# A change to a kernel

A Trainium2 kernel in Tile. Each change is traced through the code before it is run; then its result is given, and at the end why.

## The inputs

From the reference program:

~~~python
D_MODEL = 1024
BATCH = 1
SEQ = 512
DEPTH = 2
GRID_W = 64
CTX_LEN = 256
HEAD_DIM = 64
MIX_WIDTH = 1024
N_MOD = 9
FFN_HIDDEN = 2816
NORM_EPS = 1e-6
FOURIER_GROUPS = 4
FOURIER_WIDTH = FOURIER_GROUPS * HEAD_DIM
GLA_HEADS = 6
GLA_DK = 64
GLA_DV = 128
GLA_GATE_RANK = 16
GLA_TAU = 16.0
GLA_CHUNK = 64
CONV_GROUPS = 4
CONV_WIDTH = CONV_GROUPS * HEAD_DIM
CONV_TAPS = 3
DIFF_HEADS = 6
DIFF_DV = 2 * HEAD_DIM
Q_BLOCK = 128
ROPE_THETA = 10000.0
ROPE_AXIS_DIM = HEAD_DIM // 2
N_EVEN = (DEPTH + 1) // 2
N_ODD = DEPTH // 2
EVEN_SPLITS = (FOURIER_WIDTH, GLA_HEADS * GLA_DK, GLA_HEADS * GLA_DK, GLA_HEADS * GLA_DV, GLA_HEADS * GLA_DV, GLA_GATE_RANK, GLA_GATE_RANK)
EVEN_IN = sum(EVEN_SPLITS)
ODD_SPLITS = (CONV_WIDTH, CONV_WIDTH, CONV_WIDTH, DIFF_HEADS * 2 * HEAD_DIM, DIFF_HEADS * 2 * HEAD_DIM, DIFF_HEADS * DIFF_DV)
ODD_IN = sum(ODD_SPLITS)
kernel_name = 'hybrid_fnet_gla_shortconv_diffattn_prefix_dit'
~~~

The reference program's inputs, by name, type and shape:

~~~text
x: float32 [1, 512, 1024]
c: float32 [1, 1024]
ctx: float32 [1, 256, 1024]
c_ctx: float32 [1024]
ada_w: float32 [2, 1024, 9216]
ada_b: float32 [2, 9216]
norm_ffn1: float32 [2, 1024]
norm_mix: float32 [2, 1024]
norm_ffn2: float32 [2, 1024]
ffn1_w_in: float32 [2, 1024, 5632]
ffn1_w_out: float32 [2, 2816, 1024]
ffn2_w_in: float32 [2, 1024, 5632]
ffn2_w_out: float32 [2, 2816, 1024]
mix_w_out: float32 [2, 1024, 1024]
even_w_in: float32 [1, 1024, 2592]
gla_gate_w: float32 [1, 2, 16, 384]
gla_gate_b: float32 [1, 2, 384]
gla_norm: float32 [1, 128]
odd_w_in: float32 [1, 1024, 3072]
conv_w: float32 [1, 3, 256]
conv_b: float32 [1, 256]
lambda_q1: float32 [1, 64]
lambda_k1: float32 [1, 64]
lambda_q2: float32 [1, 64]
lambda_k2: float32 [1, 64]
diff_norm: float32 [1, 128]
final_norm: float32 [1024]
~~~

## The kernel

This version passes the check below. Parts that the changes do not touch are left out, as marked.

~~~python
import math
from contextlib import ExitStack
import numpy as np
import concourse.bass as bass
import concourse.tile as tile
from concourse import mybir
from concourse.masks import make_identity
from concourse._compat import with_exitstack
F32 = mybir.dt.float32
F32R = mybir.dt.float32r
I32 = mybir.dt.int32
U8 = mybir.dt.uint8
# ... lines 13 to 16 left out
P = 128
D = 1024
KD = 8
SEQ = 512
CTX = 256
TOK = SEQ + CTX
HID = 2816
NJ = HID // P
NMOD = 72
EPS = 1e-6
GRID_W = 64
GLA_HEADS = 6
DIFF_HEADS = 6
LAM_INIT = 0.8 - 0.6 * math.exp(-0.3 * 1)
# ... lines 31 to 36 stand in the diff
EARLY_E = [(0, 0, 0, 2), (0, 2, 0, 2), (0, 4, 0, 2), (1, 0, 1, 1), (1, 1, 1, 1)]
EARLY_O = [(0, 0, 0, 2), (0, 2, 0, 2), (0, 4, 0, 2)]
NSPLIT = 3
CORE0 = 4
ADAP = 4
FIRST_W = [[0, 1], [2, 3], [], [], [], [], [], []]
FIRST_DMA = "s0 h0 w0 w1 s1 w2 w3 s2 h2 s3 s4 h4 s5 h6 s6 s7 x0 s8 s9 s10 s11 s12 s13 s14 s15"
FIRST_W0 = []
FIRST_ORDER = lambda x: x
FIRST_N = [(0, 0, 0), (0, 1, 1)] + [(0, 1, 2)] * 6 + [(0, 1, 1)] * 4 + [(0, 1, 0)] * 3 + [(0, 99, 0)]
FIRST_POOL = ()
WARMK = [0, 14, 4] + [0] * 13
H2 = [(SEQ, TOK), (0, SEQ)]
STATE_STEPS = [x for c0, c1 in zip([8, 9, 10, 11, 0, 1, 2, 3, 4, 5, 6], [9, 10, 11, 0, 1, 2, 3, 4, 5, 6, 7])
               for x in ((0, c0, c1), (1, (c0 < 8) * 7 + (c0 >= 8) * 19 - c0, (c0 < 8) * 7 + (c0 >= 8) * 19 - c0 - 1))]
ODD_STRETCH = 0.55
# ... lines 53 to 73 stand in the diff
            n.scale(self.l, self.gsc, hf, m)
    def done(self, hf):
        n = self.net
        n.exp_ln_tables()
        w = hf[1] - hf[0]
        acc = n.acc[hf][:, :w]
        if self.defer:
            n.rstd(acc, w, D, n.tmpt(w), n.R[:, hf[0]:hf[1]])
        else:
            n.modulate(self.l, self.gsh, self.gsc, hf, n.rstd(acc, w, D, n.tmpt(w)), range(KD))
class Final:
    def __init__(self, net):
        self.net = net
# ... lines 87 to 89 left out
    def done(self, hf):
        self.net.final(hf)
class Net:
    def __init__(self, ctx, tc, a, out):
        self.ctx, self.tc, self.nc, self.a, self.out = ctx, tc, tc.nc, a, out
        self.uid = 0
        self.tmpw = 512
        self.turn = 1
        self.pin = False
    def nm(self, s):
        self.uid += 1
        return f"{s}_{self.uid}"
    def mmt(self, which=None):
        if which is None:
            self.turn ^= 1
            which = self.turn if self.both else 0
        return self.pss[which].tile([P, 512], F32, tag=f"mm{which}", name=self.nm("mm"))
    def psum(self, es, *bufs, norm=None):
        self.pss = [self.ps0] + [es.enter_context(self.tc.tile_pool(name=self.nm(f"ps{i}"), bufs=b, space=bass.MemoryType.PSUM))
# ... lines 109 to 116 left out
    def split(self, hi, lo, src):
        self.nc.scalar.activation(hi, src, AF.Copy)
        self.nc.vector.tensor_tensor(lo, src, hi.bitcast(F32), op=ALU.subtract)
    def load_w(self, src, n):
        return self.split_w(self.load_raw(src, n), n)
    def load_raw(self, src, n):
        raw = self.wraw.tile([P, n * P], F32, tag="w", name=self.nm("wr"))
        if len(src.shape) == 3:
            self.nc.sync.dma_start(raw.rearrange("p (m c) -> p m c", m=src.shape[0]), src.rearrange("m p c -> p m c"))
        else:
            self.nc.sync.dma_start(raw, src)
        return raw
    def split_w(self, raw, n):
        hi = self.wsp.tile([P, n, P], F32R, tag="wh", name=self.nm("wh"))
        lo = self.wsp.tile([P, n, P], F32R, tag="wl", name=self.nm("wl"))
        rv = raw.rearrange("p (k c) -> p k c", c=P)
        self.nc.scalar.activation(hi, rv, AF.Copy)
        self.wl_engine.tensor_tensor(lo, rv, hi.bitcast(F32), op=ALU.subtract)
        return hi, lo
    def mm(self, *a, **k):
        i = self.nc.tensor.matmul(*a, **k)
        if self.pin:
            self.tc.keep_in_program_order(i)
# ... lines 140 to 145 left out
    def run(gen):
        while True:
            try:
                next(gen)
            except StopIteration as e:
                return e.value
    def weave(self, core, filler, stretch):
        self.pin = True
# ... lines 154 to 171 left out
        self.pin, self.both = False, True
# ... lines 173 to 175 left out
    def alternate(*gens):
        gens = list(gens)
        waiting = 0
        while gens:
            g = gens.pop(0)
            for c in g:
                if c is None:
                    gens.append(g)
# ... lines 184 to 190 left out
                if c == 0:
                    gens.append(g)
                    break
    @staticmethod
    def take(gen, cost):
        while cost > 0:
            c = next(gen, None)
            if c is None:
# ... lines 199 to 209 stand in the diff
            self.mm3(ps, (w[0][:, k, :], w[1][:, k, :]),
                     (acts[k][0][:, t0:t1], acts[k][1][:, t0:t1]), start and k == 0, stop and k == n - 1)
            yield (t1 - t0) / 800
    def project(self, which, w, m, hf, c):
        if self.pending:
            self.pending[0] -= 1
            if self.pending[0] < 0:
                self.norm_late()
        t0, t1 = hf
        n = t1 - t0
        ps = self.mmt(which)[:m]
        w = tuple(x[:, :, :m] for x in w) if m < P else w
        a0 = self.acol(t0)
        if not self.defer or c is not None:
            yield from self.chain(ps[:, :n], w, self.A, a0, a0 + n)
            self.norm_late(hf)
            return ps[:, :n], c
        before = a0 == self.scol + 2
        a0 = min(a0, self.scol)
        yield from self.chain(ps[:, :n + 2], w, self.A, a0, a0 + n + 2)
        self.norm_late(hf)
        c = self.cpool.tile([P, 2], F32, tag="c", name=self.nm("c"), bufs=6)[:m]
        o = 0 if before else n
        with self.evac():
            self.nc.vector.tensor_copy(c, ps[:, o:o + 2])
        return ps[:, 2 * before:2 * before + n], c
    def norm_late(self, hf=None):
        if self.pending:
            _, late, last = self.pending
# ... lines 239 to 242 left out
        return self.tc.high_priority(offset=200000 if self.pin else 0)
    def acol(self, t):
        return t + 2 * (t >= self.scol)
    def scaled(self, dst, ps, hf):
        with self.evac():
            self.nc.vector.tensor_tensor(dst, ps, self.R[:ps.shape[0], hf[0]:hf[1]], op=ALU.mult)
    def hv(self, k, t0, t1):
        return self.hlat[:, k, t0:t1] if t0 < SEQ else self.hctx[:, k, t0 - SEQ:t1 - SEQ]
    def setup(self):
        ctx, tc, nc, a = self.ctx, self.tc, self.nc, self.a
        PS = bass.MemoryType.PSUM
        self.cp = ctx.enter_context(tc.tile_pool(name="cp", bufs=1))
        self.wraw = ctx.enter_context(tc.tile_pool(name="wraw", bufs=3))
        self.wsp = ctx.enter_context(tc.tile_pool(name="wsp", bufs=4))
        self.apool = ctx.enter_context(tc.tile_pool(name="apool", bufs=1))
        self.cpool = self.apool
        self.ps0 = ctx.enter_context(tc.tile_pool(name="ps0", bufs=3, space=PS))
        self.defer = False
        self.scol = SEQ
        self.wl_engine = nc.vector
        cp = self.cp
        self.hlat = cp.tile([P, KD, SEQ], F32, name="hlat")
        self.ctx_es = ExitStack()
# ... lines 266 to 272 stand in the diff
        self.gains = cp.tile([P, 7, KD], F32, name="gains")
        self.adab = cp.tile([P, 2, NMOD], F32, name="adab")
        self.mods = [cp.tile([P, 2, NMOD], F32, name=f"mod{l}") for l in range(2)]
    def load_inputs(self, sp):
        nc, a = self.nc, self.a
        self.cs = sp.tile([P, KD, 32], F32, name="cs")
        nc.vector.memset(self.cs, 0.0)
        nc.sync.dma_start(self.cs[:, :, 0:2], a["condT"])
# ... lines 281 to 283 left out
        for x in FIRST_DMA.split():
            n = int(x[1:])
            if x[0] == "s":
                w = self.wn[n] = self.adap.tile([P, KD, P], F32, tag="ada", name=self.nm("wn"))
                nc.sync.dma_start(w, a["ada0"][n // KD, n % KD])
            elif x[0] == "w":
                self.first_raw[n] = self.load_raw(a["ffn1_in"][0, n // 2 + NJ * (n % 2)], KD)
# ... lines 291 to 294 left out
    def first_norm(self, es, sp, halves):
        nc, a = self.nc, self.a
        pp = es.enter_context(self.tc.tile_pool(name="spp", bufs=1, space=bass.MemoryType.PSUM))
        cs = self.cs
        ctx, lat = halves
# ... lines 300 to 304 left out
        def sums(g, kk):
# ... lines 306 to 313 left out
            self.tc.keep_in_program_order(nc.scalar.activation(row, ps, AF.Copy))
            return row
        def columns(g, kk, row):
            pt = pp.tile([P, P], F32, tag="b", name=self.nm("spb"))
            self.tc.keep_in_program_order(nc.tensor.transpose(pt, row, self.ident))
            m = sp.tile([P, 2], F32, tag="m", name=self.nm("m"), bufs=2)
            nc.vector.tensor_reduce(m, pt.rearrange("p (b s) -> p s b", b=4)[:, 0:2, :], axis=AX.X, op=ALU.add)
            if g == 0:
                nc.vector.tensor_scalar(self.mods[0][:, :, 8 * SC1 + kk], m, b1[:, kk:kk + 1],
                                        self.gains[:, 0, kk:kk + 1], op0=ALU.add, op1=ALU.mult)
            else:
                nc.vector.tensor_scalar(self.mods[0][:, :, 8 * SH1 + kk], m,
                                        self.adab[:, 0, 8 * SH1 + kk:8 * SH1 + kk + 1], None, op0=ALU.add)
        self.exp_ln_tables()
        e = sp.tile([P, KD, 2], F32, name="e")
        x = cs[:, :, 0:2]
        nc.scalar.activation(e, x, AF.Exp, scale=-1.0)
        nc.vector.tensor_scalar(e, e, 1.0, None, op0=ALU.add)
        nc.vector.reciprocal(e, e)
# ... lines 333 to 339 stand in the diff
        todo = [(k, j) for k in range(KD) for j in range(4)]
        todo.sort(key=FIRST_ORDER)
        def products(n, kk):
            for k, j in [x for x in todo if x[0] < kk and x[1] < len(ws)][:n]:
                todo.remove((k, j))
                self.mm3(pss[j], tuple(w[:, k, :] for w in ws[j]), tuple(x[:, :SEQ] for x in self.A[k]),
                         (k, j) in first, not any(x[1] == j for x in todo))
        first = {(min(k for k, jj in todo if jj == j), j) for j in range(4)}
        acc = {}
        def square(k, hf):
            w = hf[1] - hf[0]
            sq = self.tmpt(w)
            hv = self.hv(k, *hf)
            if k % 2 == 0:
                nc.scalar.activation(sq, hv, AF.Square)
            else:
                nc.vector.tensor_tensor(sq, hv, hv, op=ALU.mult)
            if hf in acc:
                nc.gpsimd.tensor_tensor(acc[hf], acc[hf], sq, op=ALU.add)
            else:
                acc[hf] = sq
        def split(js):
            for j in js:
                self.wl_engine = nc.gpsimd if j in FIRST_POOL else nc.vector
                ws.append(self.split_w(self.first_raw[j], KD))
        self.pin = True
        split(FIRST_W0)
        for kk in range(KD):
# ... lines 368 to 371 left out
            self.scale(0, SC1, lat, kk)
            split(FIRST_W[kk])
            products(FIRST_N[kk][2], kk)
            square(kk, lat)
        for kk in range(KD):
            row = sums(1, kk)
            products(FIRST_N[8 + kk][1], KD)
            columns(1, kk, row)
            self.shift(0, SH1, kk, 2)
            self.scale(0, SC1, ctx, kk)
            products(FIRST_N[8 + kk][2], KD)
            square(kk, ctx)
# ... lines 384 to 390 stand in the diff
        return [ws[0:2], ws[2:4]], [pss[0:2], pss[2:4]]
    def load_cond(self):
        nc, a = self.nc, self.a
        raw = self.wraw.tile([P, 1024], F32, tag="w", name=self.nm("craw"))
        for s in range(2):
            if s:
                raw = self.wraw.tile([P, 1024], F32, tag="w", name=self.nm("craw"))
            nc.sync.dma_start(raw, a["cond"][s:s + 1, :].to_broadcast([P, 1024]))
            self.tc.keep_in_program_order(nc.scalar.activation(self.cond[:, s, :], raw, AF.Silu))
    def mod_tile(self, l, n, streams):
# ... lines 401 to 403 left out
        for s in range(streams):
            junk = self.adaj.tile([P, 1024], mybir.dt.bfloat16, tag="junk", name=self.nm("junk"))
            self.tc.keep_in_program_order(
                nc.vector.scalar_tensor_tensor(junk, w, 1.0, self.cond[:, s, :], op0=ALU.mult, op1=ALU.mult,
                                               accum_out=self.mods[l][:, s, n:n + 1]))
    def mod_finish(self, l, g, streams):
        nc = self.nc
        for s in range(streams):
            m = self.mods[l][:, s, 8 * g:8 * g + 8]
            nc.vector.tensor_tensor(m, m, self.adab[:, l, 8 * g:8 * g + 8], op=ALU.add)
            if g in (SC1, SCM, SC2):
                gi = 3 * l + (SC1, SCM, SC2).index(g)
# ... lines 416 to 418 left out
    def mod_steps(self, items):
        steps = []
        for l, g, st in items:
            for i in range(8):
                def f(l=l, g=g, st=st, i=i):
                    self.mod_tile(l, 8 * g + i, st)
                    if i == 7:
                        self.mod_finish(l, g, st)
                steps.append(f)
        return steps
    @staticmethod
    def segs(t0, t1):
        r = []
        if t0 < SEQ:
            r.append((t0, min(t1, SEQ), 0))
        if t1 > SEQ:
            r.append((max(t0, SEQ), t1, 1))
        return r
    def norm_acc(self, k, hf, late=False):
        nc = self.nc
        t0, t1 = hf
        w = t1 - t0
        if k == 0:
            acc = self.R[:, t0:t1] if late else self.tmp.tile([P, self.tmpw], F32, tag="t", name=self.nm("nacc"))
            nc.scalar.activation(acc[:, :w], self.hv(k, t0, t1), AF.Square)
            self.acc[hf] = acc
        else:
            acc = self.acc[hf]
# ... lines 447 to 455 left out
    def rstd(self, acc, w, n, r, out=None, engine=None):
        nc = self.nc
        ps = self.psn()[:, :w]
        parts = acc if isinstance(acc, list) else [acc]
        for i, p in enumerate(parts):
            self.mm(ps, self.ones, p, start=i == 0, stop=i == len(parts) - 1)
        v = parts[0]
        if not engine:
            nc.scalar.activation(v, ps, AF.Identity, scale=1.0 / n, bias=self.eps)
        nc.scalar.activation(r, ps, AF.Ln, scale=1.0 / n, bias=self.eps)
        if engine:
            engine.tensor_scalar(v, ps, 1.0 / n, EPS, op0=ALU.mult, op1=ALU.add)
        nc.scalar.activation(r, r, AF.Exp, scale=-0.5)
        nc.vector.tensor_tensor(v, v, r, op=ALU.mult)
        nc.vector.scalar_tensor_tensor(v, v, -0.5, r, op0=ALU.mult, op1=ALU.mult)
        out = r if out is None else out
        nc.vector.scalar_tensor_tensor(out, v, 1.5, r, op0=ALU.add, op1=ALU.mult)
        return out
    def tmpt(self, w):
        return self.tmp.tile([P, self.tmpw], F32, tag="t", name=self.nm("t"))[:, :w]
    def exp_ln_tables(self):
        self.tc.keep_in_program_order(self.nc.scalar.preload_act_table_set("natural_log_exp_and_others"))
    def modulate(self, l, gsh, gsc, hf, r, ks):
        nc = self.nc
        t0, t1 = hf
        for k in ks:
            hi, lo = self.A[k]
            for s0, s1, st in self.segs(t0, t1):
                G = self.mods[l][:, st, 8 * gsc + k:8 * gsc + k + 1]
                S = self.mods[l][:, st, 8 * gsh + k:8 * gsh + k + 1]
                n = s1 - s0
                t = self.tmp.tile([P, self.tmpw], F32, tag="t", name=self.nm("nt"))[:, :n]
                nc.vector.scalar_tensor_tensor(t, self.hv(k, s0, s1), G, r[:, s0 - t0:s1 - t0],
                                               op0=ALU.mult, op1=ALU.mult)
                a0 = self.acol(s0)
                nc.scalar.activation(hi[:, a0:a0 + n], t, AF.Identity, bias=S)
                nc.vector.scalar_tensor_tensor(lo[:, a0:a0 + n], t, S, hi[:, a0:a0 + n].bitcast(F32),
# ... lines 493 to 502 stand in the diff
        nc = self.nc
        hi, lo = self.A[k]
        for s0, s1, st in self.segs(*hf):
            G = self.mods[l][:, st, 8 * gsc + k:8 * gsc + k + 1]
            a = slice(self.acol(s0), self.acol(s0) + s1 - s0)
            nc.scalar.activation(hi[:, a], self.hv(k, s0, s1), AF.Copy, scale=G)
# ... lines 509 to 516 stand in the diff
        def unit(m, w, hf, ps=None):
            t0, t1 = hf
            if ps is None:
                ps = self.mmt()
                yield from self.chain(ps[:, :t1 - t0], w, acts, t0, t1)
            for s0, s1, st in self.segs(t0, t1):
                gate = self.mods[l][:, st, 8 * g + m:8 * g + m + 1]
                hv = self.hv(m, s0, s1)
                with self.evac() if self.pin else self.tc.high_priority(offset=2000 if last else 0):
                    nc.vector.scalar_tensor_tensor(hv, ps[:, s0 - t0:s1 - t0], gate, hv, op0=ALU.mult, op1=ALU.add)
            if last:
                last.chunk(m, hf)
                self.norm_acc(m, hf, hf is halves[-1] and not isinstance(last, Final))
            yield 0
        if last:
            self.exp_ln_tables()
        per = 2 if 2 * n <= KD else 1
        src = self.a[w_out][l][:, :, c0 * P:(c0 + n) * P]
        load = lambda m: self.load_w(src[m:m + per] if per > 1 else src[m], n * per)
# ... lines 536 to 545 left out
        ws = [self.split_w(raws.pop(0), n * per) for _ in range(NSPLIT)]
        pss = {}
        for i, hf in enumerate(halves):
            if ready and i == 0:
                for j, m, which, ms in early:
                    ps = self.mmt(which)
                    w = halves[j][1] - halves[j][0]
                    for o in range(ms):
                        pss[j, m + o] = ps[:, o * w:o * w + w], m, ms
                        yield from self.chain(pss[j, m + o][0], part(ws[m // 2], m % 2 + o), acts, *halves[j],
# ... lines 556 to 558 left out
            for m in range(8):
                if i and m == last.lag:
                    last.done(halves[i - 1])
                ps, m0, ms = pss.get((i, m), (None, 0, 0))
                for o in range(ms if m == m0 else 0):
                    yield from self.chain(pss[i, m + o][0], part(ws[m // 2], m % 2 + o), acts, *hf, [n - 1],
                                          stop=o == ms - 1)
                yield from unit(m, part(ws[m // 2], m % 2), hf, ps)
                if raws:
                    ws.append(self.split_w(raws.pop(0), n * per))
        if isinstance(last, Final):
# ... lines 570 to 575 stand in the diff
        done = 0
        W = halves[-1][1]
        for gi, grp in enumerate(FFN_GROUPS):
            hid = []
            todo = list(grp)
# ... lines 581 to 613 stand in the diff
                    self.load_cond()
                while done < upto:
                    mods[done]()
                    done += 1
            self.run(self.out_phase(l, gate, w_out, grp[0], hid, halves,
                                    last if gi == len(FFN_GROUPS) - 1 else None))
    def even_mixer(self, halves, last):
        nc, a = self.nc, self.a
        ew = a["even_w"]
        def proj(tiles, evac, first=False):
            ws = [self.load_w(ew[i], KD) for i in tiles]
            order = [(i, hf) for hf in halves for i in range(len(ws))] if first else \
                    [(i, hf) for i in range(len(ws)) for hf in halves]
            c = [None] * len(ws)
            for i, hf in order:
                ps, c[i] = yield from self.project(0, ws[i], 96 if tiles[i] == 14 else P, hf, c[i])
                evac(i, ps, c[i][:, int(hf[0] >= SEQ):][:, :1], hf)
        with ExitStack() as es:
            pool = lambda name, bufs: es.enter_context(self.tc.tile_pool(name=name, bufs=bufs))
            self.psum(es, 4)
            self.both = False
            self.tmp = pool("e_tmp", 3)
            yp = pool("e_y", 4)
            cp = pool("e_c", 1)
            Y = []
            def new_y():
                Y.append((yp.tile([P, TOK], F32R, tag="yh", name=self.nm("yh")),
                          yp.tile([P, TOK], F32R, tag="yl", name=self.nm("yl"))))
# ... lines 642 to 649 stand in the diff
            m32 = self.tmp.tile([P, self.tmpw], I32, tag="t", name=self.nm("m32"))[:, :256]
            nc.gpsimd.dma_start(m32, a["att_mask"].rearrange("p d t -> p (d t)"))
            nc.vector.tensor_copy(mask.rearrange("p d t -> p (d t)"), m32)
            smask = cp.tile([P, 384], BF16, name="smask")
            m32 = self.tmp.tile([P, self.tmpw], F32, tag="t", name=self.nm("m32"))[:, :384]
            nc.gpsimd.dma_start(m32, a["scan_mask"])
            nc.vector.tensor_copy(smask, m32)
            qk = {}
            qkp = pool("e_qk", 1)
            def pair_tiles():
                return [[qkp.tile([P, TOK], F32, tag=t, name=self.nm(t), bufs=b) for _ in range(2)]
                        for t, b in (("q2", 3), ("k2", 2))]
            def evac_to(dst, ps, c, hf):
                d = dst[:ps.shape[0], hf[0]:hf[1]]
                self.scaled(d, ps, hf)
                nc.scalar.activation(d, d, AF.Identity, bias=c)
            def pair_evac(dst, ps, c, hf):
                d0, d1 = (x[:, hf[0]:hf[1]] for x in dst)
                self.scaled(d0, ps, hf)
# ... lines 669 to 675 left out
            with ExitStack() as es2:
# ... lines 677 to 697 left out
                def ev(i, ps, c, hf):
                    if i < 2:
                        hi, lo = (x[:, hf[0]:hf[1]] for x in zf[i])
# ... lines 701 to 731 left out
                for t0, t1, nt, tabs in ((0, SEQ, 4, "dft512"), (SEQ, TOK, 2, "dft256")):
# ... lines 733 to 751 left out
                    pss = [self.mmt(1)[:, :n] for _ in range(2)]
# ... lines 753 to 766 left out
            S = hp1.tile([P, 12, P], F32, name="gS")
            nc.vector.memset(S[0:64, 8, :], 0.0)
            nc.vector.memset(S[64:128, 11, :], 0.0)
            intra, states, gated, done, heads = set(), set(), set(), set(), {}
            def gate(h):
# ... lines 772 to 815 left out
            def prep(h):
                if h in (2, 4):
                    yield from pair(h)
                if h == 1:
                    yield from output_gate(0)
                b = yield from gate(h)
                if h > 1:
                    yield from output_gate(h - 1)
                while h and h - 1 not in intra:
                    yield None
                d = decay(h, b)
                while h and h - 1 not in states:
                    yield None
                v = yield from values(h)
                heads[h] = d + (v,)
# ... lines 831 to 844 left out
            def core(h):
                qd, kd, kk, EL, vt = heads[h]
                hip = lambda: self.tc.high_priority(offset=100000)
# ... lines 848 to 855 left out
                with hip():
                    A = hp1.tile([P, TOK], F32, tag="At", name=self.nm("At"))
                    nc.gpsimd.memset(A, 0.0)
                for c in (3, 0):
                    cols = slice(c * P, (c + 3) * P)
                    with hip():
                        pss = [self.mmt(1)[:, :384] for d in range(2)]
# ... lines 863 to 928 left out
            def out(ks, *a):
                return self.out_phase(0, GM, "mix_out", ks[0], [Y[k] for k in ks], halves, *a)
# ... lines 931 to 954 left out
    def odd_mixer(self, halves, last):
# ... lines 956 to 965 left out
        with ExitStack() as es:
# ... lines 967 to 975 left out
            def new_y(pos):
                Y[pos] = (yp.tile([P, SEQ], F32R, tag="yh", name=self.nm("yh")),
# ... lines 978 to 1003 left out
            def head_proj(h):
                qr = p1.tile([P, SEQ], F32, tag="qr", name=self.nm("qr"))
                kr = p1.tile([P, TOK], F32, tag="kr", name=self.nm("kr"))
                ws = [self.load_w(ow[i + h], KD) for i in (12, 6)]
                CT, LT, (L1, L0) = (SEQ, TOK), (0, SEQ), LAT
                lo, up = slice(0, 64), slice(64, 128)
                B = lambda ap: ap.bitcast(F32)
                def project(w, jobs, dst, rot=None):
                    c = None
                    for hf in jobs:
                        t0, t1 = hf
                        ps, c = yield from self.project(0, w, P, hf, c)
                        if rot is not None and t0 < SEQ:
                            if t0 or t1 == SEQ:
                                x = self.tmpt(SEQ)
                            d = x[:, t0:t1]
                        else:
                            d = dst[:, t0:t1]
                        self.scaled(d, ps, hf)
                        nc.scalar.activation(d, d, AF.Identity, bias=c[:, int(t0 >= SEQ):][:, :1])
                        if rot is not None and t0 == 0:
                            rotary(rot, x)
                        yield 0
# ... lines 1027 to 1049 left out
                v = (p2.tile([P, TOK], F32R, tag="vh", name=self.nm("vh")),
                     p2.tile([P, TOK], F32R, tag="vl", name=self.nm("vl")))
# ... lines 1052 to 1055 left out
            hip = lambda: self.tc.high_priority(offset=100000)
# ... lines 1057 to 1065 left out
            def score_bank():
                return self.pss[2].tile([P, 2, 512], F32, tag="sc", name=self.nm("sc"))
# ... lines 1068 to 1096 left out
            def turn(h, qi, es_):
# ... lines 1098 to 1101 left out
                if qi % 2 == 0:
                    cur["at"] = (p1.tile([P, 6, 256], F32R, tag="ath", name=self.nm("ath")),
                                 p1.tile([P, 6, 256], F32R, tag="atl", name=self.nm("atl")))
# ... lines 1105 to 1134 left out
            def out(ks, *a):
                return self.out_phase(1, GM, "mix_out", ks[0], [Y[k] for k in ks], halves if a[0] else [(0, SEQ)], *a)
# ... lines 1137 to 1160 left out
            def cores():
                yield 5
                for h in range(6):
                    for qi in range(4):
                        es_ = []
                        yield lambda: h in heads and heads[h][1][qi // 2] is not None
                        first, then = scores(h, qi, es_), turn(*prev.pop()) if prev else iter(())
# ... lines 1168 to 1181 left out
            def fill():
# ... lines 1183 to 1193 left out
                while 7 not in Y:
                    yield None
                yield from out((4, 5, 6, 7), last, lambda hf: ((5, 1) in turned if hf[0] else (5, 3) in scored), EARLY_O)
            self.run(head_proj(0))
            self.weave(cores(), fill(), ODD_STRETCH)
    def final(self, hf):
        nc = self.nc
        t0, t1 = hf
        w = t1 - t0
        r = self.rstd(self.sums(hf), w, D, self.tmpt(w), engine=nc.vector)
        out = self.out.rearrange("(k p) t -> p k t", p=P)
        for k in range(KD):
            hv = self.hv(k, t0, t1)
            g = self.gains[:, 6, k:k + 1]
            if k in FINAL_POOL:
                nc.scalar.activation(hv, hv, AF.Copy, scale=g)
                nc.gpsimd.tensor_tensor(hv, hv, r, op=ALU.mult)
            else:
# ... lines 1212 to 1222 stand in the diff
            self.adaj = pool("adaj", 1)
            self.cond = pool("condp", 1).tile([P, 2, 1024], F32, name=self.nm("cond"))
            fn()
    def build(self):
        ctx, tc = self.ctx, self.tc
        self.setup()
        self.acc, self.lastsq = {}, {}
        self.pending = None
        self.keep_last = False
        self.acc_engine = self.nc.gpsimd
# ... lines 1233 to 1240 stand in the diff
                self.load_inputs(sp)
# ... lines 1242 to 1262 stand in the diff
        self.wl_engine = self.nc.gpsimd
        self.odd_mixer(HL, norm_to(1, SH2, SC2))
        self.wl_engine = self.nc.vector
        if stop < 6:
            return
        self.keep_last, self.acc_engine = True, self.nc.gpsimd
        self.ffn_scope(lambda: self.ffn(1, "ffn2_in", "ffn2_out", G2, HL, [], Final(self)))
@with_exitstack
def kernel_body(ctx: ExitStack, tc: tile.TileContext, a: dict, out: bass.AP):
    Net(ctx, tc, a, out).build()
def _consts():
    f = np.float32
    c = {}
    def dft(n, scale):
        k = np.outer(np.arange(n), np.arange(n)) % n
        ang = 2 * np.pi * k / n
        return np.cos(ang) * scale, np.sin(ang) * scale
# ... lines 1280 to 1354 left out
~~~

## The check

Each version is built for the chip and then run in the instruction-level simulator with its race detector on. The run must end, and the outputs must be finite and agree with the reference within bounds. A version can fail by a data race, a semaphore race, a deadlock, NaN or inf, wrong values, a read of memory that it has not written, or a refusal by the build. The simulator fills memory that was never written with NaN and refuses most reads of bytes that still belong to an earlier tile. Tile gives a tile its slot at its first write; tiles of one tag take their slots in the order in which the code first writes them, while other ready work may be reordered; a deadlock over slots is found when the kernel is built. The race detector takes semaphore waits and drains, with what follows from them, as order. Queue order serves between TensorE's matmuls and transposes, except in the row-tile case below; on another engine it does not order a compute instruction's write after an earlier compute instruction's read, whatever the distance. It also counts as data races, when nothing orders them, two engines on one PSUM bank and 32-partition quadrant, reads included; two matmuls from different row tiles of one tiling mode into one bank and quadrant; and two Pool instructions in which different Q7 cores both read or both write the same 16 partitions, the cores being counted from each operand's start partition. A wait on an engine's compute instruction covers its earlier compute instructions. Most reads of SBUF or PSUM bytes last written under another tensor's name are refused, padding included.

## Change 1, to the kernel above

~~~diff
--- before.py
+++ after.py
@@ -31,6 +31,7 @@
 EVEN_STRETCH = 1.2
 WARM = 10
 R1 = 7
+HIP = 300
 R2 = 5
 FINAL_POOL = (1, 3, 5)
 LATE = 3
@@ -53,21 +54,26 @@
 HEAD_POS = [0, 1, 3, 4, 5, 7]
 CONV_POS = [2, 6]
 FFN_GROUPS = [range(0, 6), range(6, 12), range(12, 18), range(18, 22)]
+FAST_GROUPS = [range(2, 6), range(6, 10), range(10, 14), range(14, 18), range(18, 22)]
+HALF = (TOK + 4) // 2
 SH1, SC1, G1, SHM, SCM, GM, SH2, SC2, G2 = range(9)
 class Normed:
     lag = 3
-    def __init__(self, net, l, gsh, gsc, defer):
+    def __init__(self, net, l, gsh, gsc, defer, scol=None):
         self.net, self.l, self.gsh, self.gsc, self.defer = net, l, gsh, gsc, defer
+        self.scol = scol
         self.new = True
     def chunk(self, m, hf):
         n = self.net
         if self.new:
             self.new = False
             n.defer = self.defer
-            n.scol = SEQ if hf[0] >= SEQ else 0
+            n.scol = self.scol or (SEQ if hf[0] >= SEQ else 0)
             n.new_acts()
             if self.defer:
-                n.R = n.apool.tile([P, TOK], F32, tag="R", name=n.nm("R"))
+                n.R = n.apool.tile([P, TOK + 4], F32, tag="R", name=n.nm("R"))
+                if self.scol:
+                    n.nc.gpsimd.memset(n.R[:, TOK:], 1.0)
                 for k in range(KD):
                     n.shift(self.l, self.gsh, k, 2 if hf[0] >= SEQ else 1)
         if self.defer:
@@ -199,11 +205,11 @@
                 return
             cost -= c
             yield c
-    def mm3(self, ps, w, rhs, start, stop):
+    def mm3(self, ps, w, rhs, start, stop, more=False):
         mm = self.mm
-        mm(ps, w[0], rhs[0], start=start, stop=False)
-        mm(ps, w[0], rhs[1], start=False, stop=False)
-        mm(ps, w[1], rhs[0], start=False, stop=stop)
+        mm(ps, w[0], rhs[0], start=start, stop=False, skip_group_check=more)
+        mm(ps, w[0], rhs[1], start=False, stop=False, skip_group_check=more)
+        mm(ps, w[1], rhs[0], start=False, stop=stop, skip_group_check=more)
     def chain(self, ps, w, acts, t0, t1, ks=None, start=True, stop=True):
         n = len(acts)
         for k in ks or range(n):
@@ -266,7 +272,8 @@
         self.hctx = self.ctx_es.enter_context(tc.tile_pool(name="hcp", bufs=1)).tile([P, KD, CTX], F32, name="hctx")
         self.ones = cp.tile([P, P], F32, name="ones")
         nc.vector.memset(self.ones, 1.0)
-        self.eps = cp.tile([P, 1], F32, name="eps")
+        eps = cp.tile([P, 2], F32, name="eps")
+        self.eps, self.gnorm = eps[:, 0:1], eps[:, 1:2]
         nc.vector.memset(self.eps, EPS)
         self.ident = cp.tile([P, P], F32, name="ident")
         make_identity(nc, self.ident)
@@ -333,7 +340,7 @@
         nc.vector.tensor_tensor(x, x, e, op=ALU.mult)
         self.defer = True
         self.new_acts()
-        self.R = self.apool.tile([P, TOK], F32, tag="R", name=self.nm("R"))
+        self.R = self.apool.tile([P, TOK + 4], F32, tag="R", name=self.nm("R"))
         self.wl_engine = nc.gpsimd
         ws = []
         pss = [self.mmt(i) for i in (0, 0, 0, 1)]
@@ -384,7 +391,7 @@
             if kk == R1:
                 self.rstd(acc[lat], SEQ, D, self.tmpt(SEQ), self.R[:, :SEQ])
         assert not todo
-        self.rstd(acc[ctx], CTX, D, self.tmpt(CTX), self.R[:, SEQ:])
+        self.rstd(acc[ctx], CTX, D, self.tmpt(CTX), self.R[:, SEQ:TOK])
         self.tc.keep_in_program_order(self.nc.scalar.preload_act_table_set("silu_and_others"))
         self.pin = False
         self.wl_engine = nc.vector
@@ -493,10 +500,14 @@
                                                op0=ALU.add, op1=ALU.subtract)
     def shift(self, l, gsh, k, streams):
         nc = self.nc
-        hi, lo = (x[:, self.scol:self.scol + 2] for x in self.A[k])
+        n = 4 if self.scol == TOK else 2
+        hi, lo = (x[:, self.scol:self.scol + n] for x in self.A[k])
         S = self.mods[l][:, 0:streams, 8 * gsh + k]
         if streams == 1:
             S = S.to_broadcast([P, 2])
+        if n == 4:
+            S = S.unsqueeze(1).to_broadcast([P, 2, 2])
+            hi, lo = (x.rearrange("p (a b) -> p a b", b=2) for x in (hi, lo))
         nc.scalar.activation(hi, S, AF.Copy)
         nc.vector.tensor_tensor(lo, S, hi.bitcast(F32), op=ALU.subtract)
     def scale(self, l, gsc, hf, k):
@@ -509,8 +520,8 @@
             nc.vector.scalar_tensor_tensor(lo[:, a], self.hv(k, s0, s1), G, hi[:, a].bitcast(F32),
                                            op0=ALU.mult, op1=ALU.subtract)
     def new_acts(self):
-        self.A = [(self.apool.tile([P, TOK + 2], F32R, tag=f"ah{k}", name=self.nm("ah")),
-                   self.apool.tile([P, TOK + 2], F32R, tag=f"al{k}", name=self.nm("al"))) for k in range(KD)]
+        self.A = [(self.apool.tile([P, TOK + 4], F32R, tag=f"ah{k}", name=self.nm("ah")),
+                   self.apool.tile([P, TOK + 4], F32R, tag=f"al{k}", name=self.nm("al"))) for k in range(KD)]
     def out_phase(self, l, g, w_out, c0, acts, halves, last, ready=None, early=()):
         nc = self.nc
         n = len(acts)
@@ -570,6 +581,184 @@
             last.done(halves[-1])
         else:
             self.pending = [LATE, halves[-1], last]
+    def hidden(self, l, w_in, batch, halves, first=None):
+        nc, a = self.nc, self.a
+        if first:
+            ws, pss = first
+        else:
+            ws = [(self.load_w(a[w_in][l, j], KD), self.load_w(a[w_in][l, NJ + j], KD)) for j in batch]
+        hs = []
+        for j in batch:
+            hs.append((self.hidp.tile([P, TOK], F32R, tag="hh", name=self.nm("hh")),
+                       self.hidp.tile([P, TOK], F32R, tag="hl", name=self.nm("hl"))))
+        cs = [[None, None] for _ in batch]
+        n = len(batch)
+        for i, hf in [(i, hf) for i in range(n) for hf in halves] if first else [(i, hf) for hf in halves for i in range(n)]:
+            (wg, wu), (hh, hl), c = ws[i], hs[i], cs[i]
+            t0, t1 = hf
+            st = int(t0 >= SEQ)
+            if first and t0 == 0:
+                pg, pu = pss[i]
+            else:
+                which = 1 if first else None
+                pg, c[0] = self.run(self.project(which, wg, P, hf, c[0]))
+                pu, c[1] = self.run(self.project(which, wu, P, hf, c[1]))
+            sg, su = self.tmpt(t1 - t0), self.tmpt(t1 - t0)
+            self.scaled(sg, pg, hf)
+            nc.scalar.activation(sg, sg, AF.Silu, bias=c[0][:, st:st + 1])
+            self.scaled(su, pu, hf)
+            nc.vector.scalar_tensor_tensor(sg, su, c[1][:, st:st + 1], sg, op0=ALU.add, op1=ALU.mult)
+            self.split(hh[:, t0:t1], hl[:, t0:t1], sg)
+        return hs
+    def sums_of_acts(self, l, gsh, gsc, tp):
+        nc = self.nc
+        TA, T3 = [], []
+        for kp in range(4):
+            b = []
+            for k in (kp, kp + 4):
+                x = self.sg.tile([P, 1024], F32, tag="sg", name=self.nm("bt"))[:, :TOK + 4]
+                for c0, c1, st in self.segs(0, TOK):
+                    nc.scalar.activation(x[:, c0:c1], self.hv(k, c0, c1), AF.Copy,
+                                         scale=self.mods[l][:, st, 8 * gsc + k:8 * gsc + k + 1])
+                S = self.mods[l][:, 0:2, 8 * gsh + k].unsqueeze(1).to_broadcast([P, 2, 2])
+                nc.scalar.activation(x[:, TOK:].rearrange("p (a b) -> p a b", b=2), S, AF.Copy)
+                b += [x[:, :HALF], x[:, HALF:]]
+            t = self.tmpt(TOK + 4)
+            t1, t2 = t[:, :HALF], t[:, HALF:]
+            nc.vector.tensor_tensor(t1, b[0], b[1], op=ALU.subtract)
+            nc.vector.scalar_tensor_tensor(t2, t1, -1.0, b[3], op0=ALU.mult, op1=ALU.subtract)
+            TA.append(tuple(tp.tile([P, TOK + 4], F32R, name=self.nm(n)) for n in ("tah", "tal")))
+            self.split(*TA[-1], t)
+            u = self.tmpt(TOK + 4)
+            t3, t4 = u[:, :HALF], u[:, HALF:]
+            nc.vector.tensor_tensor(t3, b[3], b[1], op=ALU.subtract)
+            nc.vector.scalar_tensor_tensor(t4, t2, -1.0, b[2], op0=ALU.mult, op1=ALU.subtract)
+            T3.append(tuple(tp.tile([P, HALF], F32R, name=self.nm(n)) for n in ("t3h", "t3l")))
+            self.split(*T3[-1], t3)
+            self.split(*(x[:, HALF:] for x in self.A[kp]), t4)
+        lo, hi = slice(0, HALF), slice(HALF, 2 * HALF)
+        cut = lambda x, c: tuple(y[:, c] for y in x)
+        return {1: [cut(self.A[k], lo) for k in range(4)], 2: [cut(self.A[k + 4], lo) for k in range(4)],
+                3: [cut(self.A[k + 4], hi) for k in range(4)], 4: [cut(self.A[k], hi) for k in range(4)],
+                5: [cut(x, lo) for x in TA], 6: [cut(x, hi) for x in TA], 7: T3}
+    def ffn_fast(self, l, w_in, w_out, gate, gsh, gsc, halves, last):
+        nc, a = self.nc, self.a
+        win = a[w_in][l]
+        hid = self.hidden(l, w_in, [0, 1], halves)
+        with ExitStack() as es:
+            tp = es.enter_context(self.tc.tile_pool(name=self.nm("tp"), bufs=1))
+            rhs = self.sums_of_acts(l, gsh, gsc, tp)
+            self.run(self.out_phase(l, gate, w_out, 0, hid, halves, None))
+            end = FAST_GROUPS[-1][-1]
+            R1, R2 = self.R[:, :HALF], self.R[:, HALF:]
+            W, X, Y, G, U, sgs = {}, {}, {}, {}, {}, {}
+            hid = []
+            group = list(FAST_GROUPS)
+            def half_sum(j):
+                t = sgs[j] = self.sg.tile([P, 2, 512], F32, tag="sg", name=self.nm("sg"))
+                if j >= 2:
+                    SUM(t[:, 0, :], win[j][:, :512], win[NJ + j][:, :512])
+                if j < end:
+                    SUM(t[:, 1, :], win[NJ + j + 1][:, :512], win[NJ + j + 1][:, 512:])
+            def SUM(out, x, y):
+                nc.sync.dma_start(out, x)
+                nc.gpsimd.dma_start(out, y, accum_op=ALU.add)
+            def prep(j):
+                if j <= end:
+                    r = self.load_raw(win[j], KD)
+                    w1 = self.split_w(r, KD)
+                    s = sgs[j - 1][:, 1, :]
+                    nc.vector.tensor_tensor(r[:, :512], r[:, :512], s, op=ALU.add)
+                    nc.vector.tensor_tensor(r[:, 512:], r[:, 512:], r[:, :512], op=ALU.add)
+                    w2 = self.split_w(r, KD)
+                    W[j, 1], W[j, 2], W[j, 6], W[j, 3] = (w1, 0), (w1, 4), (w2, 0), (w2, 4)
+                if j - 1 >= 2:
+                    W[j - 1, 4] = self.load_w(win[NJ + j - 1][:, 512:], 4), 0
+                if j <= end:
+                    half_sum(j)
+                    n = KD if j < end else 4
+                    w3 = self.split_w(sgs[j].rearrange("p a b -> p (a b)")[:, :n * P], n)
+                    W[j, 7], W[j + 1, 5] = (w3, 0), (w3, 4)
+            def product(ps, j, i, start=True):
+                (hi, lo), o = W.pop((j, i))
+                self.pin = True
+                for k in range(4):
+                    self.mm3(ps, (hi[:, o + k, :], lo[:, o + k, :]), rhs[i][k], start and k == 0, k == 3, not start)
+                self.pin = False
+            def p5(j):
+                Y[j] = self.mmt(0)[:, :HALF]
+                U[j] = self.tmpt(TOK + 4)
+                product(Y[j], j, 5)
+                with hip():
+                    nc.scalar.activation(U[j][:, HALF:], Y[j], AF.Copy)
+            def p1(j):
+                X[j] = self.mmt(1)[:, :HALF]
+                G[j] = self.tmpt(TOK + 4)
+                product(X[j], j, 1)
+                with hip():
+                    nc.scalar.activation(G[j][:, :HALF], X[j], AF.Copy)
+            def p3(j):
+                product(Y[j], j, 3, False)
+                with hip():
+                    nc.scalar.activation(G[j][:, HALF:], Y.pop(j), AF.Copy)
+            def p6(j):
+                product(X[j], j, 6, False)
+                g = G[j][:, HALF:]
+                with hip():
+                    nc.vector.tensor_tensor(g, X[j], g, op=ALU.add)
+            def p2(j):
+                z = self.mmt(0)[:, :HALF]
+                product(z, j, 2)
+                g = G[j]
+                with hip():
+                    nc.vector.tensor_tensor(g[:, :HALF], z, g[:, :HALF], op=ALU.add)
+                nc.vector.tensor_tensor(g, g, self.R, op=ALU.mult)
+                for t0, t1, st in self.segs(0, TOK):
+                    nc.scalar.activation(g[:, t0:t1], g[:, t0:t1], AF.Silu, bias=g[:, TOK + st:TOK + st + 1])
+            def p7(j):
+                product(X[j], j, 7, False)
+                u = U[j][:, HALF:]
+                with hip():
+                    nc.vector.tensor_tensor(u, X[j], u, op=ALU.add)
+                nc.vector.scalar_tensor_tensor(u, u, -1.0, R2, op0=ALU.mult, op1=ALU.mult)
+            def p4(j):
+                product(X[j], j, 4, False)
+                g, u = G.pop(j), U.pop(j)
+                with hip():
+                    nc.vector.scalar_tensor_tensor(u[:, :HALF], X.pop(j), -1.0, R1, op0=ALU.mult, op1=ALU.mult)
+                for t0, t1, st in self.segs(0, TOK):
+                    nc.vector.scalar_tensor_tensor(g[:, t0:t1], u[:, t0:t1], u[:, TOK + st:TOK + st + 1], g[:, t0:t1],
+                                                   op0=ALU.add, op1=ALU.mult)
+                h = (self.hidp.tile([P, TOK], F32R, tag="hh", name=self.nm("hh")),
+                     self.hidp.tile([P, TOK], F32R, tag="hl", name=self.nm("hl")))
+                self.split(*h, g[:, :TOK])
+                hid.append(h)
+            def out():
+                g = group.pop(0)
+                acts = [hid.pop(0) for _ in g]
+                self.run(self.out_phase(l, gate, w_out, g[0], acts, halves, None if group else last))
+            hip = lambda: self.tc.high_priority(offset=HIP)
+            sgs[1] = None
+            half_sum(1)
+            w3 = self.split_w(sgs[1][:, 1, :], 4)
+            W[2, 5] = w3, 0
+            p5(2)
+            for j in range(2, end + 1):
+                prep(j)
+                p1(j)
+                p3(j)
+                if j > 2:
+                    p4(j - 1)
+                p6(j)
+                p2(j)
+                if group and j - 1 == group[0][-1]:
+                    out()
+                if j < end:
+                    p5(j + 1)
+                p7(j)
+            prep(end + 1)
+            p4(end)
+            out()
     def ffn(self, l, w_in, w_out, gate, halves, mods, last, first=None):
         nc, a = self.nc, self.a
         nmod = len(mods)
@@ -581,33 +770,7 @@
             while todo:
                 batch = todo[:2] if gi == 0 and todo[0] == 0 else todo[:1]
                 todo = todo[len(batch):]
-                if gi == 0 and batch[0] == 0 and first:
-                    ws, pss = first
-                else:
-                    ws = [(self.load_w(a[w_in][l, j], KD), self.load_w(a[w_in][l, NJ + j], KD)) for j in batch]
-                hs = []
-                for j in batch:
-                    hs.append((self.hidp.tile([P, TOK], F32R, tag="hh", name=self.nm("hh")),
-                               self.hidp.tile([P, TOK], F32R, tag="hl", name=self.nm("hl"))))
-                cs = [[None, None] for _ in batch]
-                early = first and ws is first[0]
-                n = len(batch)
-                for i, hf in [(i, hf) for i in range(n) for hf in halves] if early else [(i, hf) for hf in halves for i in range(n)]:
-                    (wg, wu), (hh, hl), c = ws[i], hs[i], cs[i]
-                    t0, t1 = hf
-                    st = int(t0 >= SEQ)
-                    if early and t0 == 0:
-                        pg, pu = pss[i]
-                    else:
-                        which = 1 if early else None
-                        pg, c[0] = self.run(self.project(which, wg, P, hf, c[0]))
-                        pu, c[1] = self.run(self.project(which, wu, P, hf, c[1]))
-                    sg, su = self.tmpt(t1 - t0), self.tmpt(t1 - t0)
-                    self.scaled(sg, pg, hf)
-                    nc.scalar.activation(sg, sg, AF.Silu, bias=c[0][:, st:st + 1])
-                    self.scaled(su, pu, hf)
-                    nc.vector.scalar_tensor_tensor(sg, su, c[1][:, st:st + 1], sg, op0=ALU.add, op1=ALU.mult)
-                    self.split(hh[:, t0:t1], hl[:, t0:t1], sg)
+                hs = self.hidden(l, w_in, batch, halves, first if gi == 0 and batch[0] == 0 else None)
                 hid += hs
                 upto = -(-nmod * max(0, batch[-1] - 2) // (NJ - 3))
                 if mods and batch[0] == 0:
@@ -642,8 +805,8 @@
                 return Y[-1]
             gw = cp.tile([98, 6, P], F32R, name="gw")
             zg = cp.tile([98, TOK], F32R, name="zg")
-            small = cp.tile([P, 49], F32, name="small")
-            gnorm = small[:, 48:49]
+            small = cp.tile([P, 48], F32, name="small")
+            gnorm = self.gnorm
             decays = [(small[:, 24 * i:24 * i + 12], small[:, 24 * i + 12:24 * i + 24]) for i in range(2)]
             nc.gpsimd.dma_start(gnorm, a["gla_norm"])
             mask = cp.tile([P, 2, P], U8, name="mask")
@@ -1212,11 +1375,19 @@
                 nc.vector.scalar_tensor_tensor(hv, hv, g, r, op0=ALU.mult, op1=ALU.mult)
             if k % 2:
                 (nc.sync, nc.scalar)[k // 2 % 2].dma_start(out[:, k - 1:k + 1, t0:t1], self.hlat[:, k - 1:k + 1, t0:t1])
-    def ffn_scope(self, fn, first=False):
+    def ffn_scope(self, fn, first=False, fast=False):
         with ExitStack() as es:
             pool = lambda name, bufs: es.enter_context(self.tc.tile_pool(name=name, bufs=bufs))
             self.scope = es
             self.psum(es, 1 if first else 4)
+            if fast:
+                self.hidp = pool("hidp", 4)
+                self.tmpw = TOK + 4
+                self.tmp = pool("f_tmp", 5)
+                self.sg = pool("sgp", 2)
+                fn()
+                self.tmpw = 512
+                return
             self.hidp = pool("hidp", 7)
             self.tmp = pool("f_tmp", 7)
             self.adap = pool("adap", ADAP if first else 2)
@@ -1233,8 +1404,8 @@
         H = [(SEQ, TOK), (0, SEQ)]
         HL = [(0, 256), (256, 512)]
         stop = self.a.get("_stop", 99)
-        def norm_to(l, sh, sc, defer=True):
-            return Normed(self, l, sh, sc, defer)
+        def norm_to(l, sh, sc, defer=True, scol=None):
+            return Normed(self, l, sh, sc, defer, scol)
         def first():
             with ExitStack() as es:
                 sp = es.enter_context(self.tc.tile_pool(name="sp", bufs=1))
@@ -1242,21 +1413,19 @@
                 ws = self.first_norm(es, sp, H)
             self.pss[1] = self.scope.enter_context(self.tc.tile_pool(name="ps2", bufs=3, space=bass.MemoryType.PSUM))
             self.ffn(0, "ffn1_in", "ffn1_out", G1, H,
-                     self.mod_steps([(0, g, 2) for g in (G1, SCM, SHM, GM, SC2, SH2)]), norm_to(0, SHM, SCM), ws)
+                     self.mod_steps([(0, g, 2) for g in (G1, SCM, SHM, GM, SC2, SH2, G2)]
+                                    + [(1, g, 2) for g in (SC1, SH1, G1, SCM, SHM)]
+                                    + [(1, g, 1) for g in (GM, SC2, SH2, G2)]), norm_to(0, SHM, SCM), ws)
         self.ffn_scope(first, True)
         if stop < 2:
             return
-        self.even_mixer(H, norm_to(0, SH2, SC2))
+        self.even_mixer(H, norm_to(0, SH2, SC2, scol=TOK))
         if stop < 3:
             return
-        self.ffn_scope(lambda: self.ffn(
-            0, "ffn2_in", "ffn2_out", G2, H,
-            self.mod_steps([(0, G2, 2)] + [(1, g, 2) for g in (SC1, SH1, G1, SCM, SHM)]), norm_to(1, SH1, SC1)))
+        self.ffn_scope(lambda: self.ffn_fast(0, "ffn2_in", "ffn2_out", G2, SH2, SC2, H, norm_to(1, SH1, SC1, scol=TOK)), fast=True)
         if stop < 4:
             return
-        self.ffn_scope(lambda: self.ffn(
-            1, "ffn1_in", "ffn1_out", G1, H,
-            self.mod_steps([(1, g, 1) for g in (GM, SC2, SH2, G2)]), norm_to(1, SHM, SCM)))
+        self.ffn_scope(lambda: self.ffn_fast(1, "ffn1_in", "ffn1_out", G1, SH1, SC1, H, norm_to(1, SHM, SCM)), fast=True)
         if stop < 5:
             return
         self.ctx_es.close()
~~~

### Trace

1. Hunks in order.
- `HIP`, `FAST_GROUPS`, `HALF` = 772/2 = 386.
- `Normed` takes `scol`; `R` widens to 772; GpSimd sets `R[:, 768:]` to 1.
- `mm3` gains `more`, passed as `skip_group_check`.
- `eps` becomes [P,2]; column 1 is `gnorm`.
- `first_norm`: `R` 772 wide, last `rstd` writes `SEQ:TOK`.
- `shift` writes 4 columns when `scol == TOK`; `new_acts` 772 wide.
- New `hidden`, `sums_of_acts`, `ffn_fast`: tags sg, t, w, wh/wl, hh/hl, mm0, mm1, pool tp.
- `ffn` calls `hidden`.
- `small` shrinks to 48.
- `ffn_scope(fast)`: hidp 4, f_tmp 5, sgp 2, `tmpw` 772.
- `build`: all 16 mod groups move to the first ffn; two ffns become fast.

2. Columns with `scol=768`. `acol(t)` is t for t<768. `project` on ctx (512,768), the first half: `before` is false, `a0`=512, chain reads 512:770, 258 columns; `o`=256 picks columns 768,769, written by `shift`. lat then arrives with `c` set. `R[:, 768:772]` comes from the memset in the first `chunk`. The shift columns are therefore unscaled by `g*R`, as a bias must be.

3. Block algebra. B11=`b[0]`, B12=`b[1]`, B21=`b[2]`, B22=`b[3]`; A11,A12 gate halves, A21,A22 up halves. t1=B11−B12, t2=B12−B11−B22, t3=B22−B12, t4=B11−B12+B22−B21. s=A21+A22; w2 = (A11+s, A12+A11+s); sg[0]=A11+A21.
- G low: A11B11+A12B21, correct.
- G high: P5+P3+P1+P6. Terms in s cancel: s(B11−B12)+sB22+s(B12−B11−B22)=0. Terms in A11: B22+B11+B12−B11−B22=B12. A12: B22. Correct.
- U high, negated: P5+P1+P6+P7. A11: B11+B12−B11−B22+B22−B12=0. s gives −B22, A21 adds B22−B12: −(A21B12+A22B22). Correct.
- U low, negated: P1+P6+P7+P4: A21 gives −B11; A22 gives B12−B11−B22+t4=−B21. Correct.
The bias columns 768, 769 lie in the high half, so `u[:, TOK+st]` holds C22 there.

4. PSUM accumulation across reads. `X[j]` gets p1 with start, then p6, p7, p4 without. Each tile is its own bank, 386 ≤ 512 columns. The Trainium skill, "PSUM — Partial Sum Buffer", states that a synchronised read mid-group is allowed and that reads leave the written-bits set. mm0 (3 bufs): Y lives p5→p3, z inside p2; mm1 (4 bufs): X[j−1] and X[j]. `mmt`'s `both` handling in `out_phase` adds at most one X plus short tiles. Slots suffice.

5. Is `A[kp][:, HALF:]` overwritten before `hidden` reads it? `hidden` is traced first, so the split is a WAR that Tile orders. `rhs[3]` reads `A[k+4]` high, which is not overwritten.

6. Tag t, 5 bufs, 3088 B. Live at p4(j−1): U[j−1], G[j−1], U[j], G[j]; one spare. At the final `out()` all four are released before `norm_acc` needs slots. Closed.

7. Tag hh, 4 bufs. `hidden` takes 2, released by the first `out_phase`. Groups of 4: p4(5) runs in trip j=6, then `out()`; p4(6) in trip 7 waits on that phase's matmuls, which are traced earlier. The release comes first in order.

8. Tag sg, 2 bufs. Trip j: `s` from sgs[j−1] is read by the first add; sgs[j] is written later. sgs[j+1] needs sgs[j−1] gone, which trip j finished. At j=21 only `t[:,0,:]` is written and `n`=4 reads only it. sgs[1] has only half 1 written and only it read. The accumulating DMA is on GpSimd, as the Trainium skill "DMA: Bandwidth & Descriptors" requires, and it is a WAW on the tile, so it waits on the plain load.

9. Tags wh/wl: `self.wsp` has bufs=4. First-write order and readers:
- pre: a (p5(2)).
- prep(2): w1, w2, w3(2). w3(j) is read by p7(j) and p5(j+1). Four in total, a is released early.
- prep(3): w1(3), w2(3), w4(2), w3(3). These need the trip-2 tiles gone; all their readers (p1…p7(2), p5(3)) precede p1(3). Then four live: w1 until p2(3), w2 until p6(3), w4 until p4(2), w3 until p7(3). Exactly four, fits.

10. Trip j=6, where `out()` lies between p2(6) and p5(7), p7(6). w3(6) is first written in prep(6) and must live to p7(6). `out_phase` with n=4: `per`=2, so four weight tiles ws[0..3]; `NSPLIT`=3 split at once, the fourth after unit m=0. The printed loop is `for i, hf in halves: for m in range(8)`, so ws[0] is read again at i=1, after ws[3] is read at i=0, m=6. All four would be live together: with w3(6) that makes five in four slots.
Does this loop apply to the ffn? Lines 536–545 are left out and may hold a different path when `last` is None; the printed loop uses `last.lag` and `last.done`, which fail for None, so a `last=None` call must leave earlier. So the mid-loop `out()` calls use unseen lines, and the printed loop runs only at the final `out()`, where no W tile is live. The count of five is withdrawn. A streaming path needs only free slots, and three exist at that point.

11. Can PE order break this? `product` sets `pin`, keeping matmuls in program order; w3(6) written early only takes one slot. w/raw, 3 bufs: `r` is released after w2's split. No cycle in the printed lines.

12. SBUF in the fast scope, per partition: A 16×3104=49.7 KB; R 3.1; hlat 16.4; hctx 8.2; wraw 12.3; wsp 32.8; hidp 8×3072=24.6; f_tmp 15.5; sgp 8.2; tp 8×3104+8×1568=37.4; cp small items about 3.4 (ones, ident, mods 1152, adab 576, gains 224, c). Bytes: 49664+3104+16384+8192+12288+32768+24576+15520+8192+37376=208064, plus about 3300 gives about 211400. The Trainium skill "SBUF — State Buffer" gives about 208 KiB = 212992. About 1.5 KB remains; unprinted cp tiles could consume it. The even mixer grows by 16×~32 B at most, offset by `small` dropping to 192 B.

13. Operands. `gnorm` is DMA-written under the name eps before use. In `sums_of_acts`, t3/t4 reads both SBUF from partition 0. `tp.tile` uses unique names, hence separate slots. `self.split_w(sgs[1][:,1,:],4)` is fp32 input. fp32r matmul with 386 columns is even. p6, p2, p7 take one PSUM input each.

14. Mods: 128 steps in the first ffn; `upto` reaches 128 at batch 21. G1 (8 steps) is due by the first `out_phase` at j=5: ceil(128·3/19)=21. SCM and SHM come early too.

15. `norm_late`: `hidden` flushes the pending half through `project`, so `R` is complete before p2. In the second fast ffn, the final `out_phase` calls `new_acts` and a new `R` only after all products are traced.

16. Weighing. No fault is certain from the printed lines. The risks, in order: SBUF margin near 1.5 KB, slot deadlock on wh with exactly four live, precision of the Strassen sums. The riskiest new access is the start-less accumulation into `X[j]` after reads of its partial sums; `X[j] = self.mmt(1)` owning its bank keeps other tiles' starts off it. The forecast is a pass.

Verdict before the run: it passes the check (chance of passing: 57 in 100).

### Result

The version passed the check.

## Why change 1 passed

A near version read memory that it had not written, or went out of bounds:

~~~text
RuntimeError: Attempt to read data for sbuf tensor sg_2156_13278 (id: 1625) accessed memory that's potentially conflicting with
  - sg_2120_13012 (line 658, id: 1595)
~~~

From that version to this one:

~~~diff
--- before.py
+++ after.py
@@ -652,10 +652,9 @@
             end = FAST_GROUPS[-1][-1]
             R1, R2 = self.R[:, :HALF], self.R[:, HALF:]
-            W, raw, X, Y, G, U, sgs = {}, {}, {}, {}, {}, {}, {}
-            hid, done = [], []
+            W, X, Y, G, U, sgs = {}, {}, {}, {}, {}, {}
+            hid = []
             group = list(FAST_GROUPS)
             def half_sum(j):
                 t = sgs[j] = self.sg.tile([P, 2, 512], F32, tag="sg", name=self.nm("sg"))
-                r = raw
                 if j >= 2:
                     SUM(t[:, 0, :], win[j][:, :512], win[NJ + j][:, :512])
@@ -678,5 +677,6 @@
                 if j <= end:
                     half_sum(j)
-                    w3 = self.split_w(sgs[j].rearrange("p a b -> p (a b)"), KD)
+                    n = KD if j < end else 4
+                    w3 = self.split_w(sgs[j].rearrange("p a b -> p (a b)")[:, :n * P], n)
                     W[j, 7], W[j + 1, 5] = (w3, 0), (w3, 4)
             def product(ps, j, i, start=True):
~~~

It holds because every read of an `sg` tile covers only bytes written under that tile. The rule comes from the check and the message: most reads of bytes still belonging to an earlier tile are refused.

The weak place is the last trip, j = `end` = 21. `half_sum` fills `t[:, 1, :]` only `if j < end`, so `sgs[21]` gets columns 0:512 and nothing in 512:1024. Pool `sgp` has 2 slots, so that half holds an earlier tile's data.

The near version called `self.split_w(sgs[j].rearrange("p a b -> p (a b)"), KD)`, which reads all 1024 columns. The message shows one `sg` tile read in conflict with an earlier `sg` tile. These are likely `sgs[21]` and `sgs[19]`, since `sgs[20]` occupies the other slot; the message gives no j.

This version sets `n = KD if j < end else 4` and slices `[:, :n * P]`: 512 columns, the written half. `p7(21)` reads blocks 0 to 3 of `w3`. `W[22, 5]`, at offset 4, is never consumed, because `p5(j + 1)` stands under `if j < end`. On trips 2 to 20 the full read remains, and both `SUM` calls protect it.

The stale half fed only that unused entry, so harm on a chip is unlikely (not run).

The trace in hindsight. Step 8 decided it: "`n`=4 reads only it". Step 16 named the `X[j]` accumulation as riskiest instead.

Step 1 is false in "all 16 mod groups move": ten move (6 + 4) and join six already there.

Step 10 withdrew its count of five by inference about left-out lines. Steps 4 (`both`) and 15 (`norm_late`) also rested on left-out lines. Step 12 guessed padding and the small tiles; its 208064 recounts correctly. Step 13 assumed that unique names give separate slots.

The pass settles three doubts for build and simulator: SBUF fits, four `wh`/`wl` slots do not deadlock, and the seven-product sums stay within bounds. The chip was not run.

To carry over. When a rotating tile is filled in parts under conditions such as `if j < end`, run the first and last trips by hand and check that each reader's slice shrinks under the same condition, even where the extra result is never used.
